# A change to a kernel

A Trainium2 kernel in Tile. Each change is traced through the code before it is run; then its result is given, and at the end why.

## The inputs

From the reference program:

~~~python
D_MODEL = 2048
BATCH = 1
SEQ = 256
DEPTH = 1
DEC_BATCH = 1
DEC_SEQ = 32
PAST_LEN = 256
CHUNK = 64
Q_BLOCK = 128
HEAD_DIM = 128
SELF_WIDTH = 1536
DIFF_HEADS = SELF_WIDTH // (2 * HEAD_DIM)
DIFF_VDIM = 2 * HEAD_DIM
SB_HEADS = SELF_WIDTH // HEAD_DIM
MEM_HEADS = 4
MEM_WIDTH = MEM_HEADS * HEAD_DIM
MIX_WIDTH = SELF_WIDTH + MEM_WIDTH
N_MEM = 256
IN_WIDTH = 3 * SELF_WIDTH + MEM_WIDTH
N_BUCKETS = 32
MAX_DISTANCE = 128
PEER_HEADS = 8
PEER_QDIM = 256
N_KEYS = 128
N_EXPERTS = N_KEYS * N_KEYS
PEER_TOPK = 16
PEER_BLOCK = 256
N_MIXERS = 2
N_DIFF = (DEPTH + 1) // 2
ALPHA = (2 * DEPTH) ** 0.25
BETA = (8 * DEPTH) ** -0.25
LN_EPS = 1e-5
kernel_name = "hybrid_diffattn_stickbreak_peer_stream_step"
_drawn_inputs = setup_inputs
def setup_inputs(seed: int = 0) -> dict:
    key = jax.random.key(seed)
    ks = jax.random.split(key, 20)
    def nrm(k, shape, scale):
        return jax.random.normal(k, shape, jnp.float32) * scale
    return {
        "x_prompt": nrm(ks[0], (BATCH, SEQ, D_MODEL), 1.0),
        "x_sample": nrm(ks[1], (DEC_BATCH, DEC_SEQ, D_MODEL), 1.0),
        "cache_self_k": nrm(ks[2], (DEPTH, DEC_BATCH, PAST_LEN, SELF_WIDTH), 1.0),
        "cache_self_v": nrm(ks[3], (DEPTH, DEC_BATCH, PAST_LEN, SELF_WIDTH), 1.0),
        "cache_mem_k": nrm(ks[4], (DEPTH, DEC_BATCH, N_MEM, MEM_HEADS, HEAD_DIM), 1.0),
        "cache_mem_v": nrm(ks[5], (DEPTH, DEC_BATCH, N_MEM, MEM_HEADS, HEAD_DIM), 1.0),
        "mem_prompt": nrm(ks[6], (BATCH, N_MEM, D_MODEL), 1.0),
        "w_in": nrm(ks[7], (DEPTH, D_MODEL, IN_WIDTH), D_MODEL ** -0.5),
        "w_o": nrm(ks[8], (DEPTH, MIX_WIDTH, D_MODEL), BETA * MIX_WIDTH ** -0.5),
        "w_mem_k": nrm(ks[9], (DEPTH, D_MODEL, MEM_WIDTH), D_MODEL ** -0.5),
        "w_mem_v": nrm(ks[10], (DEPTH, D_MODEL, MEM_WIDTH), D_MODEL ** -0.5),
        "rel_bias_table": nrm(ks[11], (N_BUCKETS, DIFF_HEADS), 0.5),
        "diff_lambda": nrm(ks[12], (N_DIFF, 4, HEAD_DIM), 0.1),
        "diff_subln_g": 1.0 + nrm(ks[13], (N_DIFF, DIFF_VDIM), 0.02),
        "ln_g": 1.0 + nrm(ks[14], (DEPTH, 2, D_MODEL), 0.02),
        "ln_b": nrm(ks[15], (DEPTH, 2, D_MODEL), 0.02),
        "peer_w_q": nrm(ks[16], (DEPTH, D_MODEL, PEER_HEADS * PEER_QDIM), D_MODEL ** -0.5),
        "peer_sub_keys": nrm(ks[17], (DEPTH, PEER_HEADS, 2, N_KEYS, PEER_QDIM // 2), (PEER_QDIM // 2) ** -0.5),
        "peer_u": nrm(ks[18], (DEPTH, N_EXPERTS, D_MODEL), D_MODEL ** -0.5),
        "peer_v": nrm(ks[19], (DEPTH, N_EXPERTS, D_MODEL), BETA * PEER_HEADS ** -0.5),
    }
def setup_inputs(seed=0):
    import zlib
    import numpy as np
    out = dict(_drawn_inputs(seed))
    spreads = {}
    factors = {'diff_subln_g': 5.358, 'cache_mem_k': 4.225, 'cache_mem_v': 3.358}
    for name, (base, spread) in spreads.items():
        noise = np.random.default_rng([zlib.crc32(name.encode()), seed]).standard_normal(out[name].shape)
        drawn = base * np.exp(spread * noise) if base else spread * noise
        out[name] = __import__('jax').numpy.asarray(drawn.astype(out[name].dtype))
    for name, factor in factors.items():
        out[name] = (out[name] * factor).astype(out[name].dtype)
    return out
~~~

## The kernel

This version passes the check below. Parts that the changes do not touch are left out, as marked.

~~~python
from collections import deque
from contextlib import ExitStack
import concourse.bass as bass
import concourse.tile as tile
from concourse import mybir
from concourse._compat import with_exitstack
from concourse.masks import make_identity
F32 = mybir.dt.float32
F32R = mybir.dt.float32r
I32 = mybir.dt.int32
U32 = mybir.dt.uint32
AF = mybir.ActivationFunctionType
OP = mybir.AluOpType
AX = mybir.AxisListType
P = 128
D = 2048
DT = 16
NTOK = 288
ND = 224
NPROMPT = 256
NNEW = 32
SW = 1536
HEADS = 6
MEMH = 4
ALPHA = 2.0 ** 0.25
EPS = 1e-5
SCALE = 128.0 ** -0.5
LAM_INIT = 0.8 - 0.6
NEG = -1.0e30
NREL = 416
K = 16
NKEY = 128
SPLIT = 96
AHEAD = 2
RAW = 3
G0 = 64
GFIRST = 40
VEND = 226
URATE = 0.38
@with_exitstack
def tile_stream_step(ctx: ExitStack, tc, xT_d, xn_d, memT_d, ckT_d, cv_d, cmkT_d, cmv_d,
                     win_d, wo_d, wmk_d, wmv_d, rel_d, hot_d, lam_d, sub_d, lncol_d, lnrow_d,
                     wq_d, keys_d, ut_d, u_d, v_d,
                     y_o, kT_o, v_o, mkT_o, mv_o, dbg=None, stop=None):
    nc = tc.nc
    dbg = dbg or {}
    def dump(name, src):
        if name in dbg:
            nc.gpsimd.dma_start(dbg[name], src)
    const = ctx.enter_context(tc.tile_pool(name="const", bufs=1))
    strm = ctx.enter_context(tc.tile_pool(name="strm", bufs=3))
    psA = ctx.enter_context(tc.tile_pool(name="psA", bufs=4, space=bass.MemoryType.PSUM))
    psB = ctx.enter_context(tc.tile_pool(name="psB", bufs=4, space=bass.MemoryType.PSUM))
    dram = ctx.enter_context(tc.tile_pool(name="dram", bufs=1, space=bass.MemoryType.DRAM))
    ctx.enter_context(tc.manual_schedule())
    bank = [0]
    def num():
        bank[0] += 1
        return bank[0]
    def pa():
        return psA.tile([P, 512], F32, tag="a", name=f"pa{num()}")
    def pb():
        return psB.tile([P, 512], F32, tag="b", name=f"pb{num()}")
    def split_to(hi, lo, raw):
        nc.scalar.copy(hi, raw)
        nc.vector.tensor_sub(lo, raw, hi.bitcast(F32))
    keep = ctx.enter_context(tc.tile_pool(name="keep", bufs=1))
    x1g = keep.tile([P, D], F32, tag="x1g", name="x1g")
    e1T = keep.tile([P, ND], F32, tag="e1T", name="e1T")
    e2T = keep.tile([P, ND], F32, tag="e2T", name="e2T")
    gT = keep.tile([P, ND], F32, tag="gT", name="gT")
    ne1T = keep.tile([P, ND], F32, tag="ne1T", name="ne1T")
    ngT = keep.tile([P, ND], F32, tag="ngT", name="ngT")
    gidx = keep.tile([P, 2, 64], I32, tag="gidx", name="gidx")
    ggate = keep.tile([P, 64], F32, tag="ggate", name="ggate")
    gact = keep.tile([P, 2, 64], F32, tag="gact", name="gact")
    x1T_s = dram.tile([DT, P, ND], F32, tag="x1Ts", name="x1Ts")
    oTs = ExitStack()
    oTp = oTs.enter_context(tc.tile_pool(name="oTp", bufs=1, side="right"))
    oTh = oTp.tile([P, DT, NTOK], F32R, tag="oTh", name="oTh")
    oTl = oTp.tile([P, DT, NTOK], F32R, tag="oTl", name="oTl")
    xs = ExitStack()
    xp = xs.enter_context(tc.tile_pool(name="xp", bufs=1))
    xh = xp.tile([P, DT, NTOK], F32R, tag="xh", name="xh")
    xl = xp.tile([P, DT, NTOK], F32R, tag="xl", name="xl")
    mkT = xp.tile([P, MEMH, NPROMPT], F32, tag="mkT", name="mkT")
    mv = xp.tile([P, 2, 512], F32, tag="mv", name="mv")
    ms = ExitStack()
    memp = ms.enter_context(tc.tile_pool(name="memp", bufs=1, side="right"))
    memh = memp.tile([P, DT, NPROMPT], F32R, tag="memh", name="memh")
    meml = memp.tile([P, DT, NPROMPT], F32R, tag="meml", name="meml")
    def flat(t, a, b):
        return t[:, a:b].rearrange("p a b -> p (a b)")
    def mem_chunk(c):
        a, b = 4 * c, 4 * c + 4
        return flat(memT_d, a, b), 1024, flat(memh, a, b), flat(meml, a, b)
    def x_chunk(c):
        a, b = 3 * c, min(3 * c + 3, DT)
        return flat(xT_d, a, b), (b - a) * NTOK, flat(xh, a, b), flat(xl, a, b)
    def weight(src):
        return src, 1024, None, None
    M = [mem_chunk(c) for c in range(4)]
    X = [x_chunk(c) for c in range(6)]
    MK = [weight(wmk_d[h, half]) for h in range(MEMH) for half in range(2)]
    MV = [weight(wmv_d[u]) for u in range(8)]
# ... lines 106 to 111 left out
        A1_TILES += [("k", h, c, 12 + 2 * h + c) for c in range(2)]
        if 1 <= h <= MEMH:
            A1_TILES.append(("m", h - 1, 0, 35 + h))
    plan += [weight(win_d[t, half]) for *_, t in A1_TILES for half in range(2)]
    plan += [weight(wo_d[c, half]) for half in range(2) for c in range(4)]
    plan += [weight(wo_d[c, half]) for c in range(4, DT) for half in range(2)]
    Q_TILES = [2 * (pr + 4 * r) + c for pr in range(4) for r in range(2) for c in range(2)]
    plan += [weight(wq_d[t, half]) for half in range(2) for t in Q_TILES[:2]]
    plan += [weight(wq_d[t, half]) for t in Q_TILES[2:] for half in range(2)]
    plan += [weight(ut_d[i, half]) for i in range(NKEY) for half in range(2)]
    plan += [weight(v_d[i * P:(i + 1) * P, half * 1024:(half + 1) * 1024]) for half in range(2) for i in range(NKEY)]
    loaded, parts = {}, {}
    at = {"load": 0, "split": 0, "take": 0}
    def stream(n, ahead=AHEAD):
        while at["split"] <= min(n + ahead, len(plan) - 1):
            k = at["split"]
            while at["load"] <= min(k, len(plan) - 1):
                load_next()
            src, cols, hi, lo = plan[k]
            if hi is None:
                hi = strm.tile([P, 1024], F32R, tag="hi", name=f"hi{k}")
                lo = strm.tile([P, 1024], F32R, tag="lo", name=f"lo{k}")
                parts[k] = (hi, lo)
            split_to(hi, lo, loaded.pop(k)[:, :cols])
            at["split"] += 1
        while at["load"] <= min(n + RAW, len(plan) - 1):
            load_next()
    def load_next():
        k = at["load"]
        src, cols, _, _ = plan[k]
        raw = strm.tile([P, 1024], F32, tag="raw", name=f"raw{k}")
        nc.sync.dma_start(raw[:, :cols], src)
        loaded[k] = raw
        at["load"] += 1
    def take(ahead=AHEAD):
        while plan[at["take"]][2] is not None:
            at["take"] += 1
        n = at["take"]
        at["take"] += 1
        stream(n, ahead)
        return parts.pop(n)
    stages = []
    slow = deque()
    pace = {"rate": 0.0, "left": 0.0}
    def tick():
        for g in list(stages):
            try:
                next(g)
            except StopIteration:
                stages.remove(g)
        pace["left"] = min(pace["left"] + pace["rate"], 2.0 * pace["rate"])
        while pace["left"] > 0 and slow:
            try:
                pace["left"] -= next(slow[0])
            except StopIteration:
                slow.popleft()
    def drain(gen):
        for _ in gen:
            pass
    def mm_unit(ps, half, mh, ml, n, ticks=(3, 7)):
        hi, lo = take()
        for k in range(8):
            d = half * 8 + k
            wh, wl = hi[:, k * P:(k + 1) * P], lo[:, k * P:(k + 1) * P]
            nc.tensor.matmul(ps[:, :n], wh, mh[:, d, :n], start=(d == 0), stop=False)
            nc.tensor.matmul(ps[:, :n], wh, ml[:, d, :n], start=False, stop=False)
            nc.tensor.matmul(ps[:, :n], wl, mh[:, d, :n], start=False, stop=(d == DT - 1))
            if k in ticks:
                tick()
    def proj(mh, ml, n):
        ps = pa()
        for half in range(2):
            mm_unit(ps, half, mh, ml, n)
        return ps
    def rsqrt(pool, out, v, n, rows=P):
        t = pool.tile([P, 3, n], F32, tag=f"rs{n}", name=f"rs{num()}")[:rows]
        nc.vector.tensor_scalar(t[:, 0], v, EPS, None, op0=OP.add)
        nc.scalar.activation(t[:, 1], t[:, 0], AF.Sqrt)
        nc.vector.reciprocal(t[:, 1], t[:, 1])
        nc.vector.tensor_mul(t[:, 2], t[:, 1], t[:, 1])
        nc.vector.tensor_mul(t[:, 2], t[:, 2], t[:, 0])
        nc.vector.tensor_scalar(t[:, 2], t[:, 2], -0.5, 1.5, op0=OP.mult, op1=OP.add)
        nc.vector.tensor_mul(out, t[:, 1], t[:, 2])
    stream(-1)
    ident = const.tile([P, P], F32, tag="ident", name="ident")
    make_identity(nc, ident)
    identr = const.tile([P, P], F32R, tag="identr", name="identr")
    nc.vector.tensor_copy(identr, ident)
    iota = const.tile([P, NKEY], F32, tag="iota", name="iota")
    nc.gpsimd.iota(iota, pattern=[[1, NKEY]], base=0, channel_multiplier=0,
                   allow_small_or_imprecise_dtypes=True)
    lncol = const.tile([P, 2, DT], F32, tag="lncol", name="lncol")
    nc.gpsimd.dma_start(lncol, lncol_d)
    hot = memp.tile([32, NREL], F32, tag="hot", name="hot")
    nc.gpsimd.dma_start(hot, hot_d)
    rel = memp.tile([32, HEADS], F32, tag="rel", name="rel")
    nc.gpsimd.dma_start(rel, rel_d)
    relb = memp.tile([32, HEADS, P], F32, tag="relb", name="relb")
    bvec = memp.tile([P, HEADS, NREL], F32, tag="bvec", name="bvec")
    W = HEADS * NREL
    bias_s = dram.tile([P, W], F32, tag="bias", name="bias_s")
    def bias_job():
        nc.vector.tensor_copy(relb, rel.unsqueeze(2).to_broadcast([32, HEADS, P]))
        yield
        for h in range(HEADS):
            ps = pb()
            nc.tensor.matmul(ps[:, :NREL], relb[:, h], hot, start=True, stop=True)
            yield
            nc.scalar.copy(bvec[:, h], ps[:, :NREL])
        nc.gpsimd.dma_start(bias_s, bvec.rearrange("p a b -> p (a b)"))
# ... lines 222 to 229 left out
        hi, lo = take()
# ... lines 231 to 239 left out
    for t in range(2):
        nc.scalar.copy(mv[:, t], pv[t])
    nc.gpsimd.dma_start(mv_o.rearrange("(t p) c -> p t c", p=P), mv)
    while stages:
        tick()
    ms.close()
    ats = ExitStack()
    att = ats.enter_context(tc.tile_pool(name="att", bufs=1, side="right"))
    wk = ats.enter_context(tc.tile_pool(name="wk", bufs=2, side="right"))
    b0 = att.tile([P, HEADS, P], F32, tag="b0", name="b0")
    b1 = att.tile([P, HEADS, 2 * P], F32, tag="b1", name="b1")
    bS = att.tile([NNEW, HEADS, NTOK], F32, tag="bS", name="bS")
    bs = bias_s[:]
    def diag(off, rows, n):
        return bass.AP(tensor=bs.tensor, offset=bs.offset + off, ap=[[W - 1, rows], [NREL, HEADS], [1, n]])
    nc.gpsimd.dma_start(b0, diag(288, P, P))
    nc.gpsimd.dma_start(b1, diag(160, P, 2 * P))
    nc.gpsimd.dma_start(bS, diag(32, NNEW, NTOK))
    lamv = att.tile([P, 4, P], F32, tag="lamv", name="lamv")
    nc.gpsimd.dma_start(lamv, lam_d.unsqueeze(0).to_broadcast([P, 4, P]))
    subg = att.tile([P, 2 * P], F32, tag="subg", name="subg")
    nc.gpsimd.dma_start(subg, sub_d.to_broadcast([P, 2 * P]))
    cmk = att.tile([P, MEMH, 256], F32, tag="cmk", name="cmk")
    nc.gpsimd.dma_start(cmk, cmkT_d)
    cmv = att.tile([P, 2, 512], F32, tag="cmv", name="cmv")
    nc.gpsimd.dma_start(cmv, cmv_d)
    lams = att.tile([P, 4], F32, tag="lams", name="lams")
    lamt = att.tile([P, P], F32, tag="lamt", name="lamt")
    neglam = lams[:, 3:4]
    def setup_job():
        nc.vector.memset(b0[0:64, :, 64:128], NEG)
        nc.vector.memset(b1[0:64, :, 192:256], NEG)
        yield
        for j in range(2):
            nc.vector.scalar_tensor_tensor(lamt, lamv[:, 2 * j], 1.0, lamv[:, 2 * j + 1], op0=OP.mult, op1=OP.mult,
                                           accum_out=lams[:, j:j + 1])
        yield
        nc.scalar.activation(lams[:, 0:2], lams[:, 0:2], AF.Exp)
        yield
        nc.vector.tensor_sub(lams[:, 2:3], lams[:, 1:2], lams[:, 0:1])
        nc.vector.tensor_scalar(neglam, lams[:, 2:3], -LAM_INIT, None, op0=OP.add)
    def out_T(ps, kt):
        split_to(oTh[:, kt], oTl[:, kt], ps[:, :NTOK])
    def diff_attend(h, qT, kT, vT, ck, cv):
        vn = wk.tile([P, 2, 256], F32, tag="vn", name=f"vn{h}", bufs=1)
        vs = wk.tile([NNEW, 256], F32, tag="vs", name=f"vs{h}", bufs=1)
        tv, ts = pb(), pb()
        for t in range(2):
            for c in range(2):
                nc.tensor.transpose(tv[:, (2 * t + c) * P:(2 * t + c + 1) * P], vT[:, c, t * P:(t + 1) * P], ident)
        for c in range(2):
            nc.tensor.transpose(ts[:NNEW, c * P:(c + 1) * P], vT[:, c, NPROMPT:NTOK], ident)
        yield
        nc.scalar.copy(vn.rearrange("p a b -> p (a b)"), tv)
        nc.scalar.copy(vs, ts[:NNEW, :256])
        nc.gpsimd.dma_start(v_o[0:NPROMPT, h * 256:(h + 1) * 256].rearrange("(t p) c -> p t c", p=P), vn)
        nc.gpsimd.dma_start(v_o[NPROMPT:NTOK, h * 256:(h + 1) * 256], vs)
        TT = ((0, P, P, b0), (P, P, 2 * P, b1), (NPROMPT, NNEW, NTOK, bS))
        L = [wk.tile([P, 2, nk], F32, tag=f"L{t}", name=f"L{h}_{t}", bufs=1)[:rows]
             for t, (_, rows, nk, _) in enumerate(TT)]
        st = [wk.tile([P, 12], F32, tag=f"st{t}", name=f"st{h}_{t}")[:rows] for t, (_, rows, _, _) in enumerate(TT)]
# ... lines 301 to 307 left out
        for t in range(2):
            nk, bt = TT[t][2:]
            nc.vector.scalar_tensor_tensor(L[t], pl[t][:, :2 * nk].rearrange("p (c k) -> p c k", c=2), SCALE,
                                           bt[:, h].unsqueeze(1).to_broadcast([P, 2, nk]), op0=OP.mult, op1=OP.add)
        ps = [pb(), pb()]
        for c in range(2):
# ... lines 314 to 319 left out
        for t in range(2):
            nc.vector.tensor_reduce(out=st[t][:, 0:2], in_=L[t], op=OP.max, axis=AX.X)
            nc.vector.tensor_scalar(st[t][:, 2:4], st[t][:, 0:2], -1.0, None, op0=OP.mult)
        yield
        nc.vector.tensor_reduce(out=st[2][:, 0:2], in_=L[2], op=OP.max, axis=AX.X)
        nc.vector.tensor_scalar(st[2][:, 2:4], st[2][:, 0:2], -1.0, None, op0=OP.mult)
        def expo(t):
            for c in range(2):
                nc.scalar.activation(L[t][:, c], L[t][:, c], AF.Exp, bias=st[t][:, 2 + c:3 + c],
                                     accum_out=st[t][:, 4 + c:5 + c])
        w = [wk.tile([P, nk], F32, tag=f"w{t}", name=f"w{h}_{t}", bufs=1)[:rows]
             for t, (_, rows, nk, _) in enumerate(TT)]
        def weights(t):
            rows = TT[t][1]
            nc.vector.reciprocal(st[t][:, 6:8], st[t][:, 4:6])
            nc.vector.scalar_tensor_tensor(st[t][:, 8:9], st[t][:, 7:8], neglam[:rows], st[t][:, 4:5],
                                           op0=OP.mult, op1=OP.mult)
            nc.vector.scalar_tensor_tensor(w[t], L[t][:, 1], st[t][:, 8:9], L[t][:, 0], op0=OP.mult, op1=OP.add)
# ... lines 338 to 345 left out
        wT = [wk.tile([P, nb, rows], F32, tag=f"wT{t}", name=f"wT{h}_{t}", bufs=1)
# ... lines 347 to 368 left out
        o = [wk.tile([P, 256], F32, tag=f"o{t}", name=f"o{h}_{t}", bufs=1)[:rows] for t, (_, rows, _, _) in enumerate(TT)]
        sq = wk.tile([P, 256], F32, tag="sq", name=f"sq{h}", bufs=1)
        ss = wk.tile([P, 2, 3], F32, tag="ss", name=f"ss{h}")
# ... lines 372 to 382 left out
        rsqrt(wk, ss[:, 1], ss[:, 0], 3)
        nc.vector.tensor_scalar(ss[:, 1], ss[:, 1], 1.0 - LAM_INIT, None, op0=OP.mult)
        yield
        yield
# ... lines 387 to 398 left out
    def mem_attend(h, mq):
        TT = ((0, P, mkT[:, h]), (P, P, mkT[:, h]), (NPROMPT, NNEW, cmk[:, h]))
# ... lines 401 to 404 left out
        st = [wk.tile([P, 4], F32, tag=f"ms{t}", name=f"ms{h}_{t}")[:rows] for t, (_, rows, _) in enumerate(TT)]
        p = [wk.tile([P, 256], F32, tag=f"o{t}", name=f"mp{h}_{t}", bufs=1)[:rows] for t, (_, rows, _) in enumerate(TT)]
        yield
        for t in range(3):
            nc.vector.tensor_reduce(out=st[t][:, 0:1], in_=pl[t], op=OP.max, axis=AX.X)
            nc.vector.tensor_scalar(st[t][:, 1:2], st[t][:, 0:1], -SCALE, None, op0=OP.mult)
        yield
        for t in range(3):
            nc.scalar.activation(p[t], pl[t], AF.Exp, bias=st[t][:, 1:2], scale=SCALE, accum_out=st[t][:, 2:3])
        yield
        for t in range(3):
            nc.vector.reciprocal(st[t][:, 3:4], st[t][:, 2:3])
            nc.vector.tensor_scalar(p[t], p[t], st[t][:, 3:4], None, op0=OP.mult)
        yield
        tp = [pb(), pb()]
# ... lines 420 to 425 left out
        pT = wk.tile([P, 2, NTOK], F32, tag="pT", name=f"pT{h}", bufs=1)
# ... lines 427 to 440 left out
    def attend_chain():
        while True:
            while attends:
                busy.append(1)
                yield from attends.popleft()
                busy.pop()
                yield
            yield
    chain = attend_chain()
    stages.append(chain)
    T = {}
    for nm, h, c, _ in A1_TILES:
        if nm == "v" and c == 0:
            T = {}
            ck = wk.tile([P, 2, 256], F32, tag="ck", name=f"ck{h}")
            nc.gpsimd.dma_start(ck, ckT_d[:, h])
            cv = wk.tile([P, 2, 256], F32, tag="cv", name=f"cv{h}")
            nc.gpsimd.dma_start(cv, cv_d[:, :, h * 256:(h + 1) * 256])
        ps = proj(xh, xl, NTOK)
        if nm == "m":
            mq = wk.tile([P, NTOK], F32, tag="mq", name=f"mq{h}")
# ... lines 462 to 464 left out
        if c == 0:
            T[nm] = wk.tile([P, 2, NTOK], F32, tag=nm + "T", name=f"{nm}T{h}")
# ... lines 467 to 471 left out
    for c in range(4):
        mm_unit(pw[c], 0, oTh, oTl, NTOK, ticks=(1, 3, 5, 7))
    while attends or busy:
        tick()
    stages.remove(chain)
# ... lines 477 to 479 left out
    if stop == "A1":
        oTs.close()
        return
    x1s = ExitStack()
    x1p = x1s.enter_context(tc.tile_pool(name="x1p", bufs=1))
    x1h = x1p.tile([P, DT, NTOK], F32R, tag="x1h", name="x1h")
    x1l = x1p.tile([P, DT, NTOK], F32R, tag="x1l", name="x1l")
    qp = x1s.enter_context(tc.tile_pool(name="qp", bufs=2))
    keys = qp.tile([P, 16, NKEY], F32, tag="keys", name="keys", bufs=1)
    ns = ExitStack()
    nat = ns.enter_context(tc.tile_pool(name="nat", bufs=1))
    nwk = ns.enter_context(tc.tile_pool(name="nwk", bufs=3))
    xn = nat.tile([P, 3, D], F32, tag="xn", name="xn")
# ... lines 493 to 495 left out
    grow = nat.tile([P, 2, D], F32, tag="grow", name="grow")
    nc.gpsimd.dma_start(grow, lnrow_d[:, 0].unsqueeze(0).to_broadcast([P, 2, D]))
    nc.gpsimd.dma_start(keys, keys_d)
    stat = nat.tile([P, 3, DT, 6], F32, tag="stat", name="stat")
    mvr = nat.tile([P, 3, 4], F32, tag="mvr", name="mvr")
    def residual(c, ps):
        ot = nwk.tile([P, 3, P], F32, tag="ot", name=f"ot{c}", bufs=5)
        nc.scalar.copy(ot[:, 0:2].rearrange("p a b -> p (a b)"), ps[:, 0:256])
        nc.scalar.copy(ot[:, 2].rearrange("p (a b) -> p a b", a=2),
                       ps[:, ND:NTOK].unsqueeze(1).to_broadcast([P, 2, 64]))
        for _ in range(max(1, 8 - c)):
            yield
# ... lines 508 to 513 left out
                                       op0=OP.mult, op1=OP.add)
        for t in range(3):
            nc.vector.bn_stats(stat[:, t, c], xc[:, t])
    def start_residual(c, ps):
        g = residual(c, ps)
        next(g)
        stages.append(g)
    for c in range(4):
        mm_unit(pw[c], 1, oTh, oTl, NTOK)
        start_residual(c, pw[c])
    for c in range(4, DT):
        start_residual(c, proj(oTh, oTl, NTOK))
    while stages:
        tick()
    for t in range(3):
        nc.vector.bn_aggr(mvr[:, t, 0:2], stat[:, t].rearrange("p a b -> p (a b)"))
    rsqrt(nat, mvr[:, :, 2], mvr[:, :, 1], 3)
    nc.vector.scalar_tensor_tensor(mvr[:, :, 3], mvr[:, :, 0], -1.0, mvr[:, :, 2], op0=OP.mult, op1=OP.mult)
    oTs.close()
    dump("r1", xn)
    xcs = ExitStack()
    xcp = xcs.enter_context(tc.tile_pool(name="xcp", bufs=1, side="right"))
    ux = xcp.tile([P, DT, 2, ND], F32R, tag="ux", name="ux")
    tks = ExitStack()
    tk = tks.enter_context(tc.tile_pool(name="tk", bufs=1, side="right"))
    tw = tks.enter_context(tc.tile_pool(name="tw", bufs=1, side="right"))
    s_all = tk.tile([P, 20, 2, NKEY], F32, tag="sall", name="s_all")
    best = tk.tile([P, 3, 8, K], F32, tag="best", name="best")
    e1n = tk.tile([P, 3, 8, K], F32, tag="e1n", name="e1n")
    e2n = tk.tile([P, 3, 8, K], F32, tag="e2n", name="e2n")
    gn = tk.tile([P, 3, 8, K], F32, tag="gn", name="gn")
    ROWS = (P, 96, P)
    def topk(units):
        V = nc.vector
        st = []
        for q, (t, h, u) in enumerate(units):
            R = ROWS[t]
            def new(tag, shape, dt=F32):
                return tw.tile([P] + shape, dt, tag=f"{tag}{q}", name=f"{tag}{t}_{h}")[:R]
            st.append(dict(R=R, s=s_all[:R, u], sv=new("sv", [2, K]), si=new("si", [2, K], U32), sf=new("sf", [2, K]),
                           s2=new("s2", [2, NKEY]), ca=new("ca", [K, K]), cb=new("cb", [K, K]), pos=new("pos", [K], U32),
                           ab=new("ab", [2, K], U32), abf=new("abf", [2, K]), bv=best[:R, t, h],
                           en=(e1n[:R, t, h], e2n[:R, t, h])))
        n = len(units)
        both = [(x, c) for c in range(2) for x in st]
        for x, c in both:
            V.max(out=x["sv"][:, c, 0:8], in_=x["s"][:, c])
        for x, c in both:
            V.max_index(out=x["si"][:, c, 0:8], in_max=x["sv"][:, c, 0:8], in_values=x["s"][:, c])
            if c == 0 and x is st[-1]:
                yield 0.64 * n
        yield 0.22 * n
        for x, c in both:
            V.match_replace(out=x["s2"][:, c], in_to_replace=x["sv"][:, c, 0:8], in_values=x["s"][:, c],
                            imm_value=-3.0e38)
        yield 0.43 * n
        for x, c in both:
            V.max(out=x["sv"][:, c, 8:16], in_=x["s2"][:, c])
        yield 0.43 * n
        for x, c in both:
            V.max_index(out=x["si"][:, c, 8:16], in_max=x["sv"][:, c, 8:16], in_values=x["s2"][:, c])
        for x in st:
            R = x["R"]
            V.tensor_tensor(out=x["ca"], in0=x["sv"][:, 0].unsqueeze(2).to_broadcast([R, K, K]),
                            in1=x["sv"][:, 1].unsqueeze(1).to_broadcast([R, K, K]), op=OP.add)
        yield 0.75 * n
        for x in st:
            V.tensor_copy(x["sf"], x["si"])
            x["cf"], x["c2"] = (x[k].rearrange("p a b -> p (a b)") for k in ("ca", "cb"))
        for x in st:
            V.max(out=x["bv"][:, 0:8], in_=x["cf"])
        yield 0.45 * n
        for x in st:
            V.match_replace(out=x["c2"], in_to_replace=x["bv"][:, 0:8], in_values=x["cf"], imm_value=-3.0e38)
        for x in st:
            V.max_index(out=x["pos"][:, 0:8], in_max=x["bv"][:, 0:8], in_values=x["cf"])
        yield 0.7 * n
        for x in st:
            V.max(out=x["bv"][:, 8:16], in_=x["c2"])
        yield 0.35 * n
        for x in st:
            V.max_index(out=x["pos"][:, 8:16], in_max=x["bv"][:, 8:16], in_values=x["c2"])
        for x in st:
            V.tensor_scalar(x["ab"][:, 0], x["pos"], 4, None, op0=OP.logical_shift_right)
        for x in st:
            V.tensor_scalar(x["ab"][:, 1], x["pos"], 15, None, op0=OP.bitwise_and)
        for x in st:
            V.tensor_copy(x["abf"], x["ab"])
        yield 0.6 * n
        for c, key in ((0, "ca"), (1, "cb")):
            for x in st:
                R = x["R"]
                V.tensor_tensor(out=x[key], in0=iota[:R, 0:K].unsqueeze(1).to_broadcast([R, K, K]),
                                in1=x["abf"][:, c].unsqueeze(2).to_broadcast([R, K, K]), op=OP.is_equal)
        yield 0.7 * n
        for c, key in ((0, "ca"), (1, "cb")):
            for x in st:
                V.tensor_tensor(out=x[key], in0=x[key], in1=x["sf"][:, c].unsqueeze(1).to_broadcast([x["R"], K, K]),
                                op=OP.mult)
        yield 0.7 * n
        for c, key in ((0, "ca"), (1, "cb")):
            for x in st:
                V.tensor_reduce(out=x["en"][c], in_=x[key], op=OP.add, axis=AX.X)
        yield 0.7 * n
    def gates(t, nh):
        R = ROWS[t]
        g = gn[:R, t, :nh]
        bt = best[:R, t, :nh]
        sm = tw.tile([P, 2, 8], F32, tag="gsm", name=f"gsm{t}")[:R, :, :nh]
        nc.vector.tensor_tensor(out=g, in0=bt, in1=bt[:, :, 0:1].to_broadcast([R, nh, K]), op=OP.subtract)
        yield 0.8
        nc.scalar.activation(g, g, AF.Exp)
        yield 1.6
        nc.vector.tensor_reduce(out=sm[:, 0], in_=g, op=OP.add, axis=AX.X)
        nc.vector.reciprocal(sm[:, 1], sm[:, 0])
        nc.vector.tensor_tensor(out=g, in0=g, in1=sm[:, 1].unsqueeze(2).to_broadcast([R, nh, K]), op=OP.mult)
        yield 0.6
    def dense_choice(t):
        yield from gates(t, 8)
        R = ROWS[t]
        for src, dst in ((e1n, e1T), (e2n, e2T), (gn, gT)):
            tp = pb()
            nc.tensor.transpose(tp[:, :R], src[:R, t].rearrange("p h k -> p (h k)"), ident[:R, :R])
            yield 0.8
            nc.scalar.copy(dst[:, t * P:t * P + R], tp[:, :R])
            yield 0.8
        ts = slice(t * P, t * P + R)
        nc.vector.tensor_scalar(ne1T[:, ts], e1T[:, ts], -1.0, None, op0=OP.mult)
        nc.vector.tensor_scalar(ngT[:, ts], gT[:, ts], -1.0, None, op0=OP.mult)
        yield 0.3
    flags = {}
    def gathered_choice():
        yield from gates(2, 4)
        nc.vector.tensor_copy(ggate, gn[:, 2, 0:4].rearrange("p h k -> p (h k)"))
        ef = tw.tile([P, 2, 64], F32, tag="ef", name="ef")
        nc.vector.scalar_tensor_tensor(ef[:, 0], e1n[:, 2, 0:4].rearrange("p h k -> p (h k)"), 128.0,
                                       e2n[:, 2, 0:4].rearrange("p h k -> p (h k)"), op0=OP.mult, op1=OP.add)
        nc.vector.tensor_scalar(ef[:, 1], ef[:, 0], 2.0, 1.0, op0=OP.mult, op1=OP.add)
        nc.vector.tensor_scalar(ef[:, 0], ef[:, 0], 2.0, None, op0=OP.mult)
        nc.vector.tensor_copy(gidx, ef)
        dump("gidx", gidx)
        dump("ggate", ggate)
        flags["gathered"] = True
        yield 0.5
    def rows_job():
        for a in range(2):
            cs = slice(a * 1024, (a + 1) * 1024)
            nc.vector.tensor_mul(x1g[:, cs], xn[:, 2, cs], grow[:, 0, cs])
            yield 1.15
            nc.vector.tensor_add(x1g[:, cs], x1g[:, cs], grow[:, 1, cs])
            yield 1.15
        ns.close()
        dump("x1g", x1g)
    def copy_job():
        for d4 in range(4):
            ds = slice(4 * d4, 4 * d4 + 4)
            nc.scalar.copy(ux[:, ds, 0], x1h[:, ds, :ND].bitcast(F32))
            yield
            nc.scalar.copy(ux[:, ds, 1], x1l[:, ds, :ND].bitcast(F32))
            yield
    def normed_rows(c2):
        cw = slice(c2 * 256, (c2 + 1) * 256)
        for t in range(2):
            nc.scalar.activation(xn[:, t, cw], xn[:, t, cw], AF.Identity, bias=mvr[:, t, 3:4], scale=mvr[:, t, 2:3])
        nc.vector.tensor_scalar(xn[:, 2, cw], xn[:, 2, cw], mvr[:, 2, 2:3], mvr[:, 2, 3:4], op0=OP.mult, op1=OP.add)
    def normed_turn(c):
        tp = pb()
        cs = slice(c * P, (c + 1) * P)
        nc.tensor.transpose(tp[:, 0:P], xn[:, 0, cs], ident)
        nc.tensor.transpose(tp[:, P:2 * P], xn[:, 1, cs], ident)
        nc.tensor.transpose(tp[:, 2 * P:NTOK], xn[32:64, 2, cs], ident[32:64, 32:64])
        return tp
    def normed_split(c, tp):
        xr = nwk.tile([P, NTOK], F32, tag="xr", name=f"xr{c}", bufs=6)
        nc.vector.tensor_scalar(xr, tp[:, :NTOK], lncol[:, 0, c:c + 1], lncol[:, 1, c:c + 1], op0=OP.mult, op1=OP.add)
        split_to(x1h[:, c], x1l[:, c], xr)
        nc.gpsimd.dma_start(x1T_s[c], xr[:, :ND])
    def scores(qT, h, r, c, sp, s2):
        kk = keys[:, 2 * h + c]
        yield
        nc.tensor.matmul(sp[:, c * P:(c + 1) * P], qT[:, 0:P], kk, start=True, stop=True)
        nc.tensor.matmul(sp[:96, 256 + c * P:256 + (c + 1) * P], qT[:, P:ND], kk, start=True, stop=True)
        nc.tensor.matmul(s2[64 * r:64 * r + 64, c * P:(c + 1) * P], qT[:, ND:NTOK], kk, start=True, stop=True)
        yield
        if c == 1:
            nc.scalar.copy(s_all[:, h].rearrange("p a b -> p (a b)"), sp[:, :256])
            nc.scalar.copy(s_all[:96, 8 + h].rearrange("p a b -> p (a b)"), sp[:96, 256:])
            if r == 1:
                pr = h - 4
                nc.scalar.copy(s_all[:, 16 + pr].rearrange("p a b -> p (a b)"), s2[:, :256])
                if pr % 2:
                    at1 = min(1, len(slow))
# ... lines 706 to 709 left out
    tiles = [(pr, r, c) for pr in range(4) for r in range(2) for c in range(2)]
    banks = {}
    def done(q, ps):
        pr, r, c = tiles[q]
        h = pr + 4 * r
        if r == 0 and c == 0:
            banks["s2"] = pb()
        if c == 0:
            banks["sp"] = pb()
        qT = qp.tile([P, NTOK], F32, tag="qT", name=f"qT{q}")
        nc.scalar.copy(qT, ps[:, :NTOK])
        stages.append(scores(qT, h, r, c, banks["sp"], banks["s2"]))
    pq = [pa(), pa()]
    normed_rows(0)
# ... lines 724 to 761 left out
    gat = ctx.enter_context(tc.tile_pool(name="gat", bufs=3))
    tmpp = ctx.enter_context(tc.tile_pool(name="tmpp", bufs=2))
    bigs = ExitStack()
    bigA = bigs.enter_context(tc.tile_pool(name="bigA", bufs=1)).tile([P, SPLIT, ND], F32, tag="bigA", name="bigA")
    big = [(0, SPLIT, bigA)]
    def hrow(i):
        return bigA[:, i] if i < SPLIT else big[1][2][:, i - SPLIT]
    u_rows = u_d.rearrange("e (a d) -> (e a) d", a=2)
    v_rows = v_d.rearrange("e (a d) -> (e a) d", a=2)
    class Rows:
        def __init__(self, table, name, use):
            self.table, self.name, self.use = table, name, use
            self.tiles, self.used = {}, 0
        def fetch(self, g):
            s, a = divmod(g, 2)
            if g < 128:
                t = gat.tile([P, 1024], F32, tag="rows", name=f"{self.name}{s}_{a}")
                nc.gpsimd.indirect_dma_start(out=t, out_offset=None, in_=self.table,
                                             in_offset=bass.IndirectOffsetOnAxis(ap=gidx[:, a, s:s + 1], axis=0))
                self.tiles[g] = t
        def upto(self, n):
            while self.used < min(n, 128):
                g = self.used
                if g == 0:
                    for k in range(3):
                        self.fetch(k)
                self.use(*divmod(g, 2), self.tiles.pop(g))
                self.fetch(g + 3)
                self.used += 1
    def use_u(s, a, rows):
        nc.vector.scalar_tensor_tensor(rows, rows, 1.0, x1g[:, a * 1024:(a + 1) * 1024], op0=OP.mult, op1=OP.mult,
                                       accum_out=gact[:, a, s:s + 1])
    def one_hots(t0):
        Bt = big[2].tile([P, 2, NKEY], F32, tag="ohB", name=f"ohB{t0}")
        At = big[2].tile([P, 2, NKEY], F32, tag="ohA", name=f"ohA{t0}")
        nc.vector.tensor_tensor(out=Bt, in0=iota.unsqueeze(1).to_broadcast([P, 2, NKEY]),
                                in1=e2T[:, t0:t0 + 2].unsqueeze(2).to_broadcast([P, 2, NKEY]), op=OP.is_equal)
        for j in range(2):
            t = t0 + j
            nc.scalar.activation(At[:, j], iota, AF.Abs, bias=ne1T[:, t:t + 1])
            nc.scalar.activation(At[:, j], At[:, j], AF.Relu, bias=gT[:, t:t + 1], scale=ngT[:, t:t + 1])
        return Bt, At
    def gate_in(t0, ps, done):
        pg = ps.rearrange("p (t i) -> p i t", t=4)
        for i0, n, bt in big[:2]:
            a = min(max(done - i0, 0), n)
            if a > 0:
                sl = bt[:, 0:a, t0:t0 + 4]
                nc.vector.tensor_tensor(out=sl, in0=sl, in1=pg[:, i0:i0 + a], op=OP.mult)
            if a < n:
                nc.vector.tensor_copy(bt[:, a:n, t0:t0 + 4], pg[:, i0 + a:i0 + n])
    def finish_act(i, ps, gated):
        small = tmpp.tile([P, ND], F32R, tag="small", name=f"small{i}")
# ... lines 815 to 820 left out
        else:
            tmp = tmpp.tile([P, ND], F32, tag="tmp", name=f"tmp{i}")
# ... lines 823 to 827 left out
    def gate_jobs():
        hots, banks = {}, {}
        n2 = ND // 2
        for j in range(n2 + 4):
# ... lines 832 to 844 left out
            else:
                yield None
    gates_it = None
    gated = 0
    ug = Rows(u_rows, "ur", use_u)
    g_from = None
    pace["rate"] = URATE
    for i in range(NKEY):
        ps = pa()
        for half in range(2):
# ... lines 855 to 864 left out
            if i == G0 - 1 and half == 0:
# ... lines 866 to 868 left out
                bigB = bigs.enter_context(tc.tile_pool(name="bigB", bufs=1)).tile([P, NKEY - SPLIT, ND], F32, tag="bigB",
                                                                                 name="bigB")
                big.append((SPLIT, NKEY - SPLIT, bigB))
                ohs = ExitStack()
                big.append(ohs.enter_context(tc.tile_pool(name="ohp", bufs=2, side="right")))
                gates_it = gate_jobs()
            elif i >= G0:
                got = next(gates_it, None)
                if got:
                    c, bank_ps = got
                    gate_in(4 * c, bank_ps, i)
                    gated = 4 * c + 4
            if "gathered" in flags:
                if g_from is None:
                    g_from = n
                if i < G0:
                    ug.upto(GFIRST * (n + 1 - g_from) // (2 * G0 - g_from))
                else:
                    ug.upto(GFIRST + (128 - GFIRST) * (n + 1 - 2 * G0) // (2 * (NKEY - G0) - 4))
        g = finish_act(i, ps, gated)
        next(g)
# ... lines 890 to 896 left out
    vw = ctx.enter_context(tc.tile_pool(name="vw", bufs=2, side="right"))
    yT = ctx.enter_context(tc.tile_pool(name="yp", bufs=1, side="right")).tile([P, DT, ND], F32, tag="yT", name="yT")
    batches = {}
    def batch(b, pieces=1):
        if b < 64:
            i = 4 * (b % 32)
            bt, o = (bigA, i) if i < SPLIT else (bigB, i - SPLIT)
            hs = vw.tile([P, 4, 2, ND], F32R, tag="hs", name=f"hs{b}")
            w = 4 // pieces
            for q in range(pieces):
                split_to(hs[:, q * w:(q + 1) * w, 0], hs[:, q * w:(q + 1) * w, 1], bt[:, o + q * w:o + (q + 1) * w])
            batches[b] = hs
    batch(0, 4)
    vacc = x1g
    def gathered_h():
        nc.vector.tensor_add(gact[:, 0], gact[:, 0], gact[:, 1])
        nc.scalar.activation(gact[:, 0], gact[:, 0], AF.Gelu)
        yield 0.5
        nc.vector.tensor_mul(ggate, ggate, gact[:, 0])
        dump("hg", ggate)
        yield 0.1
        nc.vector.tensor_scalar(vacc[0:64], x1g[0:64], ALPHA, None, op0=OP.mult)
        nc.vector.memset(vacc[64:128], 0.0)
        flags["vacc"] = True
        yield 1.2
# ... lines 922 to 924 left out
    def use_v(s, a, rows):
        va = vacc[:, a * 1024:(a + 1) * 1024]
        nc.vector.scalar_tensor_tensor(va, rows, ggate[:, s:s + 1], va, op0=OP.mult, op1=OP.add)
    def evac(half, dt, acc):
        d = half * 8 + dt
        nc.vector.scalar_tensor_tensor(yT[:, d], yT[:, d], ALPHA, acc[:, :ND], op0=OP.mult, op1=OP.add)
        nc.vector.tensor_add(yT[:, d], yT[:, d], acc[:, ND:2 * ND])
    def stats(pool, rows, n):
        st = pool.tile([P, n, 6], F32, tag="nst", name=f"nst{num()}", bufs=2)[:rows]
        mr = pool.tile([P, 4], F32, tag="nmr", name=f"nmr{num()}", bufs=2)[:rows]
        return st, mr
    def scale_shift(pool, st, mr, rows):
        nc.vector.bn_aggr(mr[:, 0:2], st.rearrange("p a b -> p (a b)"))
        rsqrt(pool, mr[:, 2:3], mr[:, 1:2], 1, rows)
        nc.vector.scalar_tensor_tensor(mr[:, 3:4], mr[:, 0:1], -1.0, mr[:, 2:3], op0=OP.mult, op1=OP.mult)
    def ln_row(t, which, rows, c):
        nc.gpsimd.dma_start(t, lnrow_d[which:which + 1, 1, c * 1024:(c + 1) * 1024].to_broadcast([rows, 1024]))
    last = {}
    def finish_gathered():
        up = [gat.tile([P, 1024], F32, tag="rows", name=f"up{c}") for c in range(2)]
# ... lines 945 to 952 left out
        gb = [gat.tile([P, 1024], F32, tag="rows", name=f"gb{j}") for j in range(2)]
# ... lines 954 to 961 left out
        for c in range(2):
# ... lines 963 to 970 left out
            if c == 0:
                gb = [gat.tile([P, 1024], F32, tag="rows", name=f"gb{2 + j}") for j in range(2)]
# ... lines 973 to 975 left out
        for c in range(2):
            ln_row(vacc[:, c * 1024:(c + 1) * 1024], 0, P, c)
            t = gat.tile([P, 1024], F32, tag="rows", name=f"bb{c}")
            ln_row(t, 1, P, c)
            last[c] = t
    vg = Rows(v_rows, "vr", use_v)
    v_from = None
    accs = None
    for half in range(2):
        for i in range(NKEY):
            n = half * NKEY + i
            if i == 0:
                before = accs
                accs = [None] * 8
            hi, lo = take()
            if i % 4 == 1:
                batch(n // 4 + 1)
            hs = batches[n // 4]
            for dt in range(8):
                if i == 0:
                    if before:
                        evac(half - 1, dt, before[dt])
                    accs[dt] = pa() if dt < 4 else pb()
                wh, wl = hi[:, dt * P:(dt + 1) * P], lo[:, dt * P:(dt + 1) * P]
                nc.tensor.matmul(accs[dt][:, :2 * ND], wh, hs[:, i % 4].rearrange("p a t -> p (a t)"), start=(i == 0),
                                 stop=False, skip_group_check=True)
                nc.tensor.matmul(accs[dt][:, :ND], wl, hs[:, i % 4, 0], start=False, stop=(i == NKEY - 1),
                                 skip_group_check=True)
            if i % 4 == 3:
# ... lines 1005 to 1007 left out
            if "vacc" in flags and vg.used < 128:
                if v_from is None:
                    v_from = n
                vg.upto(128 * (n + 1 - v_from) // (VEND - v_from))
# ... lines 1012 to 1016 left out
    fin = ctx.enter_context(tc.tile_pool(name="fin", bufs=1))
    for dt in range(8):
        evac(1, dt, accs[dt])
    rows2 = (P, 96)
    nat2 = {}
    sm = [stats(fin, rows2[t], 4) for t in range(2)]
    for g in range(4):
        for t in range(2):
            R = rows2[t]
# ... lines 1026 to 1028 left out
            nat2[g, t] = tp
            nc.vector.bn_stats(sm[t][0][:, g], tp[:R])
    for t in range(2):
        scale_shift(fin, sm[t][0], sm[t][1], rows2[t])
    for t in range(2):
        R = rows2[t]
        mr = sm[t][1]
        for g in range(4):
            cs = slice(g * 512, (g + 1) * 512)
            o = fin.tile([P, 512], F32, tag=f"o{t}_{g}", name=f"fo{t}_{g}")[:R]
# ... lines 1039 to 1043 left out
def _bucket_hot():
    import numpy as np
    rel = np.arange(NREL) - 288
    n = np.abs(rel)
    big = 8 + sum((n >= t).astype(np.int64) for t in (12, 16, 23, 32, 46, 64, 91))
    b = np.where(rel > 0, 16, 0) + np.where(n < 8, n, big)
    return (np.arange(32)[:, None] == b[None, :]).astype(np.float32)
def _layout(i):
    import numpy as np
    def c(a):
        return np.ascontiguousarray(a)
    def wtile(w):
        return c(w.reshape(2, 8, P, w.shape[1] // P, P).transpose(3, 0, 2, 1, 4).reshape(-1, 2, P, 1024))
    x = np.concatenate([i["x_prompt"][0], i["x_sample"][0]], 0)
    xn = np.stack([x[0:128], x[128:256], np.concatenate([x[224:288], x[224:288]], 0)], 1)
    ln = np.stack([i["ln_g"][0], i["ln_b"][0]], 0)
    return {
        "xT": c(x.reshape(NTOK, DT, P).transpose(2, 1, 0)),
        "xn": c(xn),
# ... lines 1063 to 1077 left out
        "wq": wtile(i["peer_w_q"][0]),
        "keys": c(i["peer_sub_keys"][0].transpose(3, 0, 1, 2).reshape(P, 16, NKEY)),
        "ut": c(i["peer_u"].reshape(P, P, 2, 8, P).transpose(0, 2, 4, 3, 1).reshape(P, 2, P, 1024)),
        "u": c(i["peer_u"][0]),
        "v": c(i["peer_v"][0]),
    }
_OUTS = [("y", (NTOK, D)), ("kT", (SW, NTOK)), ("vn", (NTOK, SW)), ("mkT", (512, 256)), ("mvn", (256, 512))]
def kernel(**inputs):
# ... lines 1086 to 1090 left out
    args = [nc.dram_tensor("in_" + n, a.shape, mybir.dt.from_np(a.dtype), kind="ExternalInput").ap()
            for n, a in arrays.items()]
    args += [nc.dram_tensor("out_" + n, s, F32, kind="ExternalOutput").ap() for n, s in _OUTS]
# ... lines 1094 to 1097 left out
    k = kT.T
    return (y[None, :256], y[None, 256:], np.ascontiguousarray(k[None, None, :256]), v[None, None, :256],
            np.ascontiguousarray(mkT.T).reshape(1, 1, 256, 4, 128), mv.reshape(1, 1, 256, 4, 128),
            np.ascontiguousarray(k[None, None, 256:]), v[None, None, 256:])
~~~

## The check

Each version is built for the chip and then run in the instruction-level simulator with its race detector on. The run must end, and the outputs must be finite and agree with the reference within bounds. A version can fail by a data race, a semaphore race, a deadlock, NaN or inf, wrong values, a read of memory that it has not written, or a refusal by the build. The simulator fills memory that was never written with NaN and refuses most reads of bytes that still belong to an earlier tile. Tile gives a tile its slot at its first write; tiles of one tag take their slots in the order in which the code first writes them, while other ready work may be reordered; a deadlock over slots is found when the kernel is built.

## Change 1, to the kernel above

~~~diff
--- before.py
+++ after.py
@@ -32,7 +32,7 @@
 NKEY = 128
 SPLIT = 96
 AHEAD = 2
-RAW = 3
+RAW = 4
 G0 = 64
 GFIRST = 40
 VEND = 226
@@ -139,7 +139,7 @@
     def load_next():
         k = at["load"]
         src, cols, _, _ = plan[k]
-        raw = strm.tile([P, 1024], F32, tag="raw", name=f"raw{k}")
+        raw = strm.tile([P, 1024], F32, tag="raw", name=f"raw{k}", bufs=RAW)
         nc.sync.dma_start(raw[:, :cols], src)
         loaded[k] = raw
         at["load"] += 1
@@ -267,6 +267,8 @@
     lamt = att.tile([P, P], F32, tag="lamt", name="lamt")
     neglam = lams[:, 3:4]
     def setup_job():
+        for _ in range(14):
+            yield
         nc.vector.memset(b0[0:64, :, 64:128], NEG)
         nc.vector.memset(b1[0:64, :, 192:256], NEG)
         yield
@@ -541,17 +543,17 @@
     best = tk.tile([P, 3, 8, K], F32, tag="best", name="best")
     e1n = tk.tile([P, 3, 8, K], F32, tag="e1n", name="e1n")
     e2n = tk.tile([P, 3, 8, K], F32, tag="e2n", name="e2n")
-    gn = tk.tile([P, 3, 8, K], F32, tag="gn", name="gn")
+    gn = best
     ROWS = (P, 96, P)
     def topk(units):
         V = nc.vector
         st = []
         for q, (t, h, u) in enumerate(units):
             R = ROWS[t]
-            def new(tag, shape, dt=F32):
-                return tw.tile([P] + shape, dt, tag=f"{tag}{q}", name=f"{tag}{t}_{h}")[:R]
+            def new(tag, shape, dt=F32, share=None, q=q, R=R, t=t, h=h):
+                return tw.tile([P] + shape, dt, tag=f"{share or tag}{q}", name=f"{tag}{t}_{h}")[:R]
             st.append(dict(R=R, s=s_all[:R, u], sv=new("sv", [2, K]), si=new("si", [2, K], U32), sf=new("sf", [2, K]),
-                           s2=new("s2", [2, NKEY]), ca=new("ca", [K, K]), cb=new("cb", [K, K]), pos=new("pos", [K], U32),
+                           s2=new("s2", [2, NKEY]), ca=new("ca", [K, K]), new=new, pos=new("pos", [K], U32),
                            ab=new("ab", [2, K], U32), abf=new("abf", [2, K]), bv=best[:R, t, h],
                            en=(e1n[:R, t, h], e2n[:R, t, h])))
         n = len(units)
@@ -579,6 +581,7 @@
         yield 0.75 * n
         for x in st:
             V.tensor_copy(x["sf"], x["si"])
+            x["cb"] = x["new"]("cb", [K, K], share="s2")
             x["cf"], x["c2"] = (x[k].rearrange("p a b -> p (a b)") for k in ("ca", "cb"))
         for x in st:
             V.max(out=x["bv"][:, 0:8], in_=x["cf"])
@@ -620,7 +623,8 @@
         g = gn[:R, t, :nh]
         bt = best[:R, t, :nh]
         sm = tw.tile([P, 2, 8], F32, tag="gsm", name=f"gsm{t}")[:R, :, :nh]
-        nc.vector.tensor_tensor(out=g, in0=bt, in1=bt[:, :, 0:1].to_broadcast([R, nh, K]), op=OP.subtract)
+        nc.vector.tensor_copy(sm[:, 1], bt[:, :, 0])
+        nc.vector.tensor_tensor(out=g, in0=bt, in1=sm[:, 1].unsqueeze(2).to_broadcast([R, nh, K]), op=OP.subtract)
         yield 0.8
         nc.scalar.activation(g, g, AF.Exp)
         yield 1.6
@@ -645,7 +649,7 @@
     def gathered_choice():
         yield from gates(2, 4)
         nc.vector.tensor_copy(ggate, gn[:, 2, 0:4].rearrange("p h k -> p (h k)"))
-        ef = tw.tile([P, 2, 64], F32, tag="ef", name="ef")
+        ef = tw.tile([P, 2, 64], F32, tag="ca0", name="ef")
         nc.vector.scalar_tensor_tensor(ef[:, 0], e1n[:, 2, 0:4].rearrange("p h k -> p (h k)"), 128.0,
                                        e2n[:, 2, 0:4].rearrange("p h k -> p (h k)"), op0=OP.mult, op1=OP.add)
         nc.vector.tensor_scalar(ef[:, 1], ef[:, 0], 2.0, 1.0, op0=OP.mult, op1=OP.add)
~~~

### Trace

1. The diff in order.
 - `RAW` goes 3 to 4. It is the prefetch distance in `stream`.
 - Tag `raw` in pool `strm` gets `bufs=RAW`, so 4 slots of 4096 B instead of 3.
 - `setup_job` yields 14 times before its memsets on `b0`, `b1` and the lambda work on `lams`.
 - `gn` becomes the same tile as `best` (1536 B removed).
 - `new` in `topk` gets a `share` argument and bound defaults. `cb` is no longer made at the start.
 - `cb` is made after `V.tensor_copy(x["sf"], x["si"])`, in tag `s2{q}`.
 - `gates` copies the row maxima into `sm[:, 1]` and subtracts from there.
 - `ef` moves from tag `ef` to tag `ca0`.

2. Streaming. Can the loads ask for more than 4 live raw slots?
 - `stream(-1)` splits k=0 and 1, loading each just before its split, then `while at["load"] <= min(n + RAW, ...)` loads up to 3. Raw 0 and 1 already have their split traced; raw 2 and 3 wait.
 - `stream(1)`, from the first `take`, splits 2 and 3, whose raws are present, then loads raw4 and raw5 into slots 0 and 1, whose readers (the splits of raw0 and raw1) precede them in program order.
 - Middle trip n=100: split reaches 102, load reaches 104, outstanding raw103 and raw104. At the end `len(plan) - 1` bounds both loops.
 - At most three raws are unsplit on leaving `stream`, and the slot reused by raw k+4 has its split of raw k traced earlier. Even a jump over a few `hi`-given entries loads one and splits one per trip. There is no cycle over slots.

3. Space. Do 4096 extra bytes per partition fit?
 - In the top-k phase the removals are 1536 (`gn`), 1024 per unit (`cb`) and 512 (`ef`). The unit count per call is in left-out lines (706 to 709); with two units the sum is exactly 4096, so growth is 0, and with more units it shrinks.
 - That phase, before the change, in bytes, without `mvr` and the `rsqrt` tile: `x1h`+`x1l` 36864, `keys` 8192, `qT` 4608, `xn` 24576, `grow` 16384, `stat` 1152, `ot` 7680, `xr` 6912, `ux` 28672, `s_all` 20480, four choice tiles 6144, `strm` 36864, `keep` 13952, `const` 1664, and for two units `tw` 7552+576: 222272. The passing kernel therefore holds about that much.
 - The U phase after the change: `bigA` 86016, `bigB` 28672, `strm` 40960, `keep` and `const` 15616, `gat` 12288, `tmpp` about 3584, `ux` 28672, `ohp` 4096: 219904, below the peak already carried.
 - Attention: `xp` 45056, `oTp` 36864, `att` 27920, `strm` 40960, `keep` and `const` 15616, printed `wk` tags about 44280: 210696. Left-out lines of `diff_attend` and `mem_attend` may add tags, but there is about 11 KiB below the same peak.
 - The V phase: `bigs` 114688, `strm` 40960, 15616, `gat` and `tmpp` 15872, `vw` and `yT` 28992: 216128. It also stays below.

4. `setup_job`. Could an attention read `b0` or `neglam` before they are traced as written?
 - The generator does 14 bare yields, memsets on the 15th `next`, lambda products on the 16th, exp on the 17th, and `neglam` on the 18th.
 - Each `proj` ticks twice per half, so 4 times. Head 0 has tiles v, q, k with two columns each; k comes last among them per `A1_TILES += [("k", h, c, 12 + 2 * h + c) ...]`. `diff_attend` takes `qT`, `kT` and `vT`, so it can begin only after six projections, 24 ticks.
 - The line that starts `setup_job` is left out. `while stages: tick()` ran before `ats`, and `chain` is appended just before the loop, so a stage placed there finishes at tick 18, before tick 24. A full `drain` would finish sooner. `slow` cannot hold it: its yields of None would break the subtraction, and its rate is 0 at that time.
 - The first bias read (`bt[:, h]` in `scalar_tensor_tensor`) follows at least a further yield, and `neglam[:rows]` comes later still. The margin is six ticks.

5. `gn = best`. Does an in-place subtract destroy its own subtrahend?
 - Element 0 of each head would be overwritten with 0 if read through `best`. The new line `nc.vector.tensor_copy(sm[:, 1], bt[:, :, 0])` saves it: shapes [R, nh] on both sides, and for t=2 R=128, nh=4.
 - The subtract then reads `g` at the same addresses as it writes, and the maximum from `sm`. The Trainium skill warns that a same-engine read after write needs a semaphore even on VectorE; Tile tracks the dependency through `sm` and emits it.
 - `sm[:, 1]` is later overwritten by `nc.vector.reciprocal(sm[:, 1], sm[:, 0])`, after the subtract in program order, with the write-after-read tracked.
 - Later users of raw best scores: `bv` is used only inside `topk`, per `t, h`; `gates(t)` runs over its own t. `dense_choice` transposes `gn[:R, t]`, and `gathered_choice` reads `gn[:, 2, 0:4]`; both want the gates. No reader of raw scores remains after `gates`.

6. `cb` in tag `s2{q}`. Is `s2` dead by then?
 - Its last reader is `V.max_index(out=x["si"][:, c, 8:16], ..., in_values=x["s2"][:, c])`, traced before the loop that makes `cb`. The first write to `cb` is `match_replace(out=x["c2"], ...)`. Both tiles are 1024 B.
 - First-write order for one tag is s2, cb, s2 of the next call, cb. The slot frees each time before the next is written: the final `cb` reader is the `tensor_reduce`, in the last section.
 - Does another `topk` interleave? `tick` advances only `slow[0]` until StopIteration, and insertion is at `min(1, len(slow))`, never ahead of a running one.
 - Late call of `x["new"]`: defaults `q=q, R=R, t=t, h=h` hold each unit's values, so unit 0 gets `s20` and not the last unit's slot. `x["cb"]` is set before `x["c2"]` and the later `x[key]` loops.

7. `ef` in tag `ca0`. That is the real tag of unit 0's `ca` (`f"{share or tag}{q}"` with q=0), 1024 B against `ef` 512 B. The preceding `ca` is finished at its `tensor_reduce`; `ef` ends at `nc.vector.tensor_copy(gidx, ef)`, with no yield between creation and that copy. Any later `ca` is written after it.

8. Weighing. Every rename, slot share and delay is closed by a printed line. The riskiest access is the in-place subtract on `best`, closed by the `tensor_copy` into `sm[:, 1]`. The delayed `setup_job` comes next, with its starting line unseen, closed by 18 against 24 ticks. The forecast is a pass, with small residual doubt over space and the unseen start.

Verdict before the run: it passes the check (chance of passing: 89 in 100).

### Result

The version passed the check.

## Why change 1 passed

A near version deadlocked:

~~~text
DeadlockException: Deadlock detected!
Tile cb0_4_5870 (needed by I-5886, InstMatchReplace from kernel.py::590) is waiting for a slot of tag 's21' of pool 'tw' (bufs=1); all of that tag's slots are held by cb0_4_5868.
Tile raw156_5979 (needed by I-5980, InstDMACopy from kernel.py::143) is waiting for a slot of tag 'raw' of pool 'strm' (bufs=4); all of that tag's slots are held by raw152_5810, raw153_5853, raw154_5896, raw155_5931.
Tile hi155_6012 (needed by I-6014, InstTensorCopy from kernel.py::65) is waiting for a slot of tag 'hi' of pool 'strm' (bufs=3); all of that tag's slots are held by hi152_5892, hi153_5927, hi154_5975.
[cut]
~~~

From that version to this one:

~~~diff
--- before.py
+++ after.py
@@ -551,5 +551,5 @@
         for q, (t, h, u) in enumerate(units):
             R = ROWS[t]
-            def new(tag, shape, dt=F32, share=None):
+            def new(tag, shape, dt=F32, share=None, q=q, R=R, t=t, h=h):
                 return tw.tile([P] + shape, dt, tag=f"{share or tag}{q}", name=f"{tag}{t}_{h}")[:R]
             st.append(dict(R=R, s=s_all[:R, u], sv=new("sv", [2, K]), si=new("si", [2, K], U32), sf=new("sf", [2, K]),
@@ -624,5 +624,6 @@
         bt = best[:R, t, :nh]
         sm = tw.tile([P, 2, 8], F32, tag="gsm", name=f"gsm{t}")[:R, :, :nh]
-        nc.vector.tensor_tensor(out=g, in0=bt, in1=bt[:, :, 0:1].to_broadcast([R, nh, K]), op=OP.subtract)
+        nc.vector.tensor_copy(sm[:, 1], bt[:, :, 0])
+        nc.vector.tensor_tensor(out=g, in0=bt, in1=sm[:, 1].unsqueeze(2).to_broadcast([R, nh, K]), op=OP.subtract)
         yield 0.8
         nc.scalar.activation(g, g, AF.Exp)
~~~

The easiest place to break was the late call `x["cb"] = x["new"]("cb", [K, K], share="s2")`. It runs after the unit loop has ended, so a `new` that looked up `q`, `R`, `t` and `h` at call time would see the last unit's values for every unit. The line that keeps it right is `def new(tag, shape, dt=F32, share=None, q=q, R=R, t=t, h=h):`, which binds each unit's own values when `new` is defined; this is Python's late-binding rule, seen in the code.

The near version lacks those defaults. Its message shows the effect: `cb0_4_5870` waits for tag `s21`, held by `cb0_4_5868`. Two tiles carry the same name stem `cb0_4` and the same tag, so both units asked for the last unit's slot. With `bufs=1` the second, needed by the `InstMatchReplace`, cannot be placed while the first is still to be read by later operations on its `ca`/`cb` pair. The waits on `raw` and `hi` likely follow from that stall.

Here unit 0 takes `s20` and unit 1 `s21`, each after the last `max_index` on its own `s2`. The other differing line, the copy into `sm[:, 1]`, saves the row maximum before the in-place subtract; the message does not test it.

On a chip. No chip run of this version is shown, and a pass in the simulator leaves that open.

The trace in hindsight. The forecast was right, and step 6 decided it: it named the bound defaults and unit 0's `s20`. One miscount stands in step 3: "`keys` 8192, `qT` 4608" is false for `qT`, since 288 × 4 × 2 is 2304 B; the printed list then adds to 219968, not 222272. The closing comparison for the U phase, 219904, still lies below it, by 64 B. The attention margin in step 3 is wrong for the same reason: 219968 less 210696 is 9272 B, about 9 KiB and not "about 11 KiB". Steps 3 and 4 rested partly on left-out lines (unit count, extra `wk` tags, where `setup_job` starts); the pass settles the fit and the delay for the simulator. Step 5's in-place subtract is closed by the copy, as said.

To carry over. When a change calls a closure after the loop that defined it, check that each loop variable it uses for a tag is bound per iteration; otherwise all units ask for one single-buffer slot.
